# Two-layer attention-retention block, gated feed-forward layers and a four-branch token mixer

A Trainium2 kernel in Tile, and a series of changes to it. Each change is traced through the code, then its result is given.

The kernel keeps the activations as eight [128, 512] fp32 tiles `x`, channels on partitions, and runs two layers of attention and retention, feed-forward blocks and a mixer whose four kinds of branch are generators stepped by `MIX_ORDER`. Most projections go through `proj_cm` or `proj_tm`: weights and inputs are split into a high and a low fp32r part, and three matmuls per 128-row slice accumulate in one `mm` tile of `psm`. The RMS scale is taken from `sumsq_add`, which adds up the squares of the channel tiles, and `sum_tok`, which sums over channels with matmuls against `ones`; `bcast_tok` spreads the result over partitions and each projection of `z` is multiplied by the scale on its way out of PSUM. In `layer`, `ffn` and `mixer` the first two projections are issued before `sum_tok`, so that the tensor engine has work while the scale is computed. No semaphore is written by hand in the printed lines: recorded reads and writes of each tile give the waits, and a slot is released only after all accessors of its tile.

## The inputs

The reference program's inputs, by name, type and shape:

~~~text
x: float32 [1, 512, 1024]
positions: int32 [512]
norm_gain: float32 [2, 1024]
w_in: float32 [2, 1024, 4096]
w_out: float32 [2, 1024, 1024]
rel_bias: float32 [2, 8, 513]
final_gain: float32 [1024]
norm_ffn1_2: float32 [1, 1024]
ffn1_w_in_2: float32 [1, 1024, 5632]
ffn1_w_out_2: float32 [1, 2816, 1024]
norm_mix_2: float32 [1, 1024]
w_in_2: float32 [1, 1024, 3344]
w_out_2: float32 [1, 1024, 1024]
pool_w_2: float32 [1, 4, 64, 64]
pool_b_2: float32 [1, 256]
pool_scale_2: float32 [1, 256]
hgrn_lb_logits_2: float32 [1, 256]
hgrn_norm_2: float32 [1, 256]
rwkv_mu_2: float32 [1, 1024]
rwkv_w0_2: float32 [1, 256]
rwkv_w2_2: float32 [1, 64, 256]
rwkv_a0_2: float32 [1, 256]
rwkv_a2_2: float32 [1, 64, 256]
rwkv_g2_2: float32 [1, 128, 256]
rwkv_k_k_2: float32 [1, 256]
rwkv_k_a_2: float32 [1, 256]
rwkv_r_k_2: float32 [1, 256]
rwkv_ln_w_2: float32 [1, 256]
rwkv_ln_b_2: float32 [1, 256]
gla_w2_2: float32 [1, 16, 256]
gla_b_2: float32 [1, 256]
gla_norm_2: float32 [1, 256]
norm_ffn2_2: float32 [1, 1024]
ffn2_w_in_2: float32 [1, 1024, 5632]
ffn2_w_out_2: float32 [1, 2816, 1024]
norm_final_2: float32 [1024]
~~~

## The kernel

This version passes the check below. Parts that the changes do not touch are left out, as marked.

~~~python
from contextlib import ExitStack
import numpy as np
import concourse.bass as bass
import concourse.tile as tile
from concourse import mybir
F32 = mybir.dt.float32
F32R = mybir.dt.float32r
I32 = mybir.dt.int32
BF16 = mybir.dt.bfloat16
AF = mybir.ActivationFunctionType
ALU = mybir.AluOpType
AX = mybir.AxisListType
PSUM = bass.MemoryType.PSUM
T = 512
D = 1024
NT = T // 128
ND = D // 128
EPS = 1e-6
DFF = 2816
NFF = DFF // 128
NEG = -1e30
MAGIC = 12582912.0
NBT = 17
NBU = 15
MIX_ORDER = ("r0 g0 r0 g0 r0 g1 r0 g0 r0 g0 g1 r0 g0 r1 r0 g0 h r0 g1 r0 g1 r1 h r1 g1 r1 g1 "
             "h r1 h r1 p h p r1 h r1 h h r1 h h h h")
W_ORDER = (6, 7, 0, 1, 4, 5, 2, 3)
VEC_WIDTHS = [
# ... lines 29 to 32 left out
VEC = {}
# ... lines 34 to 37 left out
NVEC = _o
LEVELS = (64, 32, 16, 8, 4, 2, 1)
CST_WIDTHS = [("ident", 128), ("invf", 1), ("sgn", 1), ("mLQ", 128), ("m32", 64), ("m64", 64),
              ("pinv", 2), ("pcnt", 32)]
DEC_W = 4 * T
CST = {}
# ... lines 44 to 47 left out
NCST = _o
def constants():
# ... lines 50 to 52 left out
    c["invf"] = np.tile(inv.astype(np.float32), 2)[:, None]
# ... lines 54 to 65 left out
def level_masks():
    s = np.arange(128)[:, None]
    out = []
    for m in LEVELS:
        t = np.arange(128).reshape(-1, 2, m)[:, 1, :].reshape(1, 64)
        out.append((s // (2 * m) == t // (2 * m)) & (s % (2 * m) < m))
    return np.concatenate(out, axis=1).astype(np.float32)
def decay_table():
    p = np.arange(128)[:, None]
    j = np.arange(T)[None, :]
    dec = np.zeros((128, 4, T), np.float64)
    for h in range(4):
        g = 1.0 - 2.0 ** (-5.0 - h)
        dec[:, h] = g ** np.abs(j - p) * 128.0 ** -0.5 * ((j // 64) >= (p // 64))
    return dec.reshape(128, 4 * T).astype(np.float32)
# ... lines 81 to 93 left out
class Build:
    def __init__(self, tc, a, ctx, stop=None):
        self.tc, self.nc, self.a, self.ctx, self.stop = tc, tc.nc, a, ctx, stop
    def pool(self, name, bufs=1, space=None, ctx=None):
        kw = {"space": space} if space is not None else {}
        return (ctx or self.ctx).enter_context(self.tc.tile_pool(name=name, bufs=bufs, **kw))
    def setup(self):
# ... lines 101 to 112 left out
        for c in range(ND):
            t = self.xp.tile([128, T], F32, tag="x", name="x")
            nc.sync.dma_start(out=t, in_=self.a["xT"][c * 128:(c + 1) * 128, :])
            self.x.append(t)
        self.vec = p.tile([128, NVEC], F32, name="vec")
        nc.scalar.dma_start(out=self.vec, in_=self.a["vecs"])
        self.cst = p.tile([128, NCST], F32, name="cst")
        nc.scalar.dma_start(out=self.cst, in_=self.a["cst"])
        self.ones = p.tile([128, 128], F32, name="ones")
        nc.vector.memset(self.ones, 1.0)
        self.ident = self.C("ident")
    def C(self, n):
        o, w = CST[n]
        return self.cst[:, o:o + w]
    def V(self, n, i):
        o, _ = VEC[n]
        return self.vec[:, o + i:o + i + 1]
    def wunit(self, src, nk=ND, dst=None):
        nc = self.nc
        raw = self.wp.tile([128, 8, 128], F32, tag="wraw", name="wraw")
        nc.sync.dma_start(out=raw[:, :nk, :], in_=src.rearrange("(k p) n -> p k n", p=128))
        if dst is None:
            hi = self.wp.tile([128, 8, 128], F32R, tag="whi", name="whi")
            lo = self.wp.tile([128, 8, 128], F32R, tag="wlo", name="wlo")
        else:
            hi, lo = dst
        nc.scalar.copy(hi[:, :nk, :], raw[:, :nk, :])
        nc.vector.tensor_tensor(out=lo[:, :nk, :], in0=raw[:, :nk, :], in1=hi[:, :nk, :].bitcast(F32),
                                op=ALU.subtract)
        return hi, lo
    def split(self, src, pool, tag, scale=None, bufs=None):
        nc = self.nc
        kw = {} if bufs is None else {"bufs": bufs}
        hi = pool.tile([128, T], F32R, tag=tag + "h", name=tag + "h", **kw)
        lo = pool.tile([128, T], F32R, tag=tag + "l", name=tag + "l", **kw)
        if scale is None:
            nc.scalar.copy(hi, src)
            nc.vector.tensor_tensor(out=lo, in0=src, in1=hi.bitcast(F32), op=ALU.subtract)
        else:
            nc.scalar.activation(out=hi, in_=src, func=AF.Copy, scale=scale)
            nc.vector.scalar_tensor_tensor(out=lo, in0=src, scalar=scale, in1=hi.bitcast(F32),
                                           op0=ALU.mult, op1=ALU.subtract)
        return hi, lo
    def mm3(self, out, lh, ll, rh, rl, start, stop):
        mm = self.nc.tensor.matmul
        mm(out, lhsT=lh, rhs=rh, start=start, stop=False)
        mm(out, lhsT=lh, rhs=rl, start=False, stop=False)
        mm(out, lhsT=ll, rhs=rh, start=False, stop=stop)
    def proj_cm(self, src, z, order=range(ND)):
        hi, lo = self.wunit(src)
        ps = self.psm.tile([128, T], F32, tag="mm", name="mm")
        for i, k in enumerate(order):
            self.mm3(ps, hi[:, k, :], lo[:, k, :], z[k][0], z[k][1], i == 0, i == ND - 1)
        return ps
    def proj_tm(self, w, tt, z):
        ps = self.psm.tile([128, T], F32, tag="mm", name="mm")[:, :256]
        hi, lo = w
        s = slice(tt * 128, (tt + 1) * 128)
        for k in range(ND):
            self.mm3(ps, z[k][0][:, s], z[k][1][:, s], hi[:, k, :], lo[:, k, :], k == 0, k == ND - 1)
        return ps
    def rsqrt(self, m, n, k=""):
        nc = self.nc
        y = self.sm.tile([128, 16], F32, tag="rsy" + k, name="rsy")[:, :n]
        t = self.sm.tile([128, 16], F32, tag="rst" + k, name="rst")[:, :n]
        nc.vector.tensor_scalar(out=t.bitcast(I32), in0=m.bitcast(I32), scalar1=1, scalar2=None,
                                op0=ALU.logical_shift_right)
        nc.vector.tensor_scalar(out=y.bitcast(I32), in0=t.bitcast(I32), scalar1=-1.0,
                                scalar2=float(0x5F3759DF), op0=ALU.mult, op1=ALU.add)
        for _ in range(3):
            nc.vector.tensor_tensor(out=t, in0=y, in1=y, op=ALU.mult)
            nc.vector.scalar_tensor_tensor(out=t, in0=t, scalar=-0.5, in1=m, op0=ALU.mult, op1=ALU.mult)
            nc.vector.scalar_tensor_tensor(out=y, in0=t, scalar=1.5, in1=y, op0=ALU.add, op1=ALU.mult)
        return y
    def sumsq_add(self, st, src, scale=None):
        nc = self.nc
        if st.get("acc") is None:
            st["acc"] = self.tmp.tile([128, T], F32, tag="nacc", name="nacc", bufs=2)
            dst = st["acc"]
        else:
            dst = self.tmp.tile([128, T], F32, tag="nsq", name="nsq")
        kw = {} if scale is None else {"scale": scale}
        nc.scalar.activation(out=dst, in_=src, func=AF.Square, **kw)
        if dst is not st["acc"]:
            nc.vector.tensor_tensor(out=st["acc"], in0=st["acc"], in1=dst, op=ALU.add)
    def sum_tok(self, acc, n=NT):
        ps = self.psc.tile([128, T], F32, tag="c", name="c")
        for t in range(n):
            self.nc.tensor.matmul(ps[:, t:t + 1], lhsT=acc[:, t * 128:(t + 1) * 128],
                                  rhs=self.ones[:, 0:1], start=True, stop=True)
        return ps[:, :n]
    def mean_eps(self, sums, n, count, eps):
        m = self.sm.tile([128, 16], F32, tag="rsm", name="rsm")[:, :n]
        self.nc.vector.tensor_scalar(out=m, in0=sums, scalar1=1.0 / count, scalar2=eps,
                                     op0=ALU.mult, op1=ALU.add)
        return m
    def bcast_tok(self, r, pool, tag):
        nc = self.nc
        ps = pool.tile([128, T], F32, tag=tag, name="bc")
        for t in range(NT):
            dg = self.tmp.tile([128, 128], F32, tag="dg", name="dg", bufs=2)
            nc.vector.tensor_scalar(out=dg, in0=self.ident, scalar1=r[:, t:t + 1], scalar2=None,
                                    op0=ALU.mult)
            nc.tensor.matmul(ps[:, t * 128:(t + 1) * 128], lhsT=self.ones, rhs=dg, start=True, stop=True)
        return ps
    def zsplit(self, c, gain):
        return self.split(self.x[c], self.zp, f"z{c}", scale=gain)
    def tables(self):
        nc = self.nc
        self.decay = self.b1.tile([128, 4, T], F32, name="decay")
# ... lines 223 to 225 left out
        tl = lambda tag, name, dt=F32: b1.tile([128, T], dt, tag="g", name=name, bufs=8)
# ... lines 227 to 240 left out
        def frac(v):
            g.tensor_scalar(out=r, in0=v, scalar1=MAGIC, scalar2=-MAGIC, op0=ALU.add, op1=ALU.add)
            g.tensor_tensor(out=v, in0=v, in1=r, op=ALU.subtract)
        for part, n in ((ahi.bitcast(F32), 4), (alo, 3)):
            for c in turn_pieces()[:n]:
                g.tensor_scalar(out=y, in0=part, scalar1=c, scalar2=None, op0=ALU.mult)
                frac(y)
                g.tensor_tensor(out=tn, in0=tn, in1=y, op=ALU.add)
        for dst, off in ((self.sinT, 0.0), (self.cosT, 0.25)):
            g.tensor_scalar(out=y, in0=tn, scalar1=off, scalar2=None, op0=ALU.add)
            frac(y)
            g.tensor_scalar(out=y, in0=y, scalar1=0.49999997, scalar2=-0.49999997, op0=ALU.min, op1=ALU.max)
            nc.scalar.activation(out=dst, in_=y, func=AF.Sin, scale=2.0 * np.pi)
        g.tensor_scalar(out=self.sinT, in0=self.sinT, scalar1=self.C("sgn"), scalar2=None, op0=ALU.mult)
    def first_block(self):
        nc = self.nc
        with ExitStack() as ctx:
            b1 = self.pool("b1", 1, ctx=ctx)
            self.b1 = b1
            self.cosT = b1.tile([128, T], F32, name="cosT")
            self.sinT = b1.tile([128, T], F32, name="sinT")
            self.st = {}
            self.z = []
            for c in range(ND):
                self.sumsq_add(self.st, self.x[c])
                self.z.append(self.zsplit(c, self.V("gain0", c)))
            for l in range(2):
                self.layer(l)
    def layer(self, l):
        nc = self.nc
        b1 = self.b1
        z = self.z
        w_in = self.a["w_in"]
        first = {(g, 0): self.proj_cm(w_in[l, :, g * 512:g * 512 + 128], z) for g in (0, 1)}
        sums = self.sum_tok(self.st["acc"])
        rt = self.rsqrt(self.mean_eps(sums, NT, D, EPS), NT)
        rtm = b1.tile([128, NT], F32, tag="rtm", name="rtm", bufs=2)
        nc.vector.tensor_copy(out=rtm, in_=rt)
        bc = self.bcast_tok(rtm, self.psb, "b")
        R = b1.tile([128, T], F32, tag="R", name="R")
        nc.scalar.copy(R, bc)
        CR = b1.tile([128, T], F32, tag="CR", name="CR")
        SR = b1.tile([128, T], F32, tag="SR", name="SR")
        def col(g, u):
            c0 = g * 512 + u * 128
            return w_in[l, :, c0:c0 + 128]
        def scaled(g, u, scale, tag, bufs):
            ps = first.pop((g, u), None) or self.proj_cm(col(g, u), z)
            t = b1.tile([128, T], F32, tag=tag, name=tag, bufs=bufs)
            nc.vector.scalar_tensor_tensor(out=t, in0=ps, scalar=scale, in1=R, op0=ALU.mult, op1=ALU.mult)
            return t
        def rotated(g, u, tag):
            ps = self.proj_cm(col(g, u), z)
            t = b1.tile([128, T], F32, tag=tag, name=tag, bufs=3)
            s = b1.tile([128, T], F32, tag="s", name="s", bufs=4)
            nc.vector.tensor_tensor(out=t, in0=ps, in1=CR, op=ALU.mult)
            nc.vector.tensor_tensor(out=s[0:64, :], in0=ps[64:128, :], in1=SR[0:64, :], op=ALU.mult)
            nc.vector.tensor_tensor(out=s[64:128, :], in0=ps[0:64, :], in1=SR[64:128, :], op=ALU.mult)
            nc.gpsimd.tensor_tensor(out=t, in0=t, in1=s, op=ALU.add)
            return t
        def values(g, u):
            hi = b1.tile([128, 8, 256], F32R, tag="vhi", name="vhi")
            lo = b1.tile([128, 8, 256], F32R, tag="vlo", name="vlo")
            for j in range(2):
                cs = slice(128 * j, 128 * j + 128)
                self.wunit(col(g, 2 * u + j), dst=(hi[:, :, cs], lo[:, :, cs]))
            t = b1.tile([128, NT, 256], F32, tag="v", name="v", bufs=2)
            for tt in range(NT):
                ps = self.proj_tm((hi, lo), tt, z)
                nc.scalar.activation(out=t[:, tt, :], in_=ps, func=AF.Copy, scale=rtm[:, tt:tt + 1])
            return t
        def gate(g, u):
            t = scaled(g, u, 0.5, "g", 8)
            th = self.tmp.tile([128, T], F32, tag="th", name="th")
            nc.scalar.activation(out=th, in_=t, func=AF.Tanh)
            nc.vector.scalar_tensor_tensor(out=t, in0=th, scalar=1.0, in1=t, op0=ALU.add, op1=ALU.mult)
            return t
        def attention(p, q, k, v, g):
            po = self.psc.tile([128, T], F32, tag="c", name="po")
            bias = []
            for h in range(2):
                t = b1.tile([128, T], F32, tag="bias", name="bias", bufs=4)
# ... lines 323 to 325 left out
            for t in range(NT):
                n = 128 * (t + 1)
                pss = []
                for h in range(2):
                    hr = slice(64 * h, 64 * h + 64)
                    ps = self.psa.tile([128, T], F32, tag="a", name="s")[:, :n]
# ... lines 332 to 334 left out
                for h in range(2):
                    s = b1.tile([128, T], F32, tag="s", name="s", bufs=4)[:, :n]
                    mx = self.sm.tile([128, 4], F32, tag="mx", name="mx")
# ... lines 338 to 343 left out
                    pt = self.psb.tile([128, T], F32, tag="b", name="pt")[:, :n]
# ... lines 345 to 347 left out
                    pT = b1.tile([128, T], F32, tag="pT", name="pT", bufs=4)[:, :n]
# ... lines 349 to 357 left out
        def retention(h, q, k, v, g):
            po = self.psc.tile([128, T], F32, tag="c", name="po")
            vc = 128 * (h % 2)
            for kt in range(NT):
                n = T - 128 * kt
                ps = self.psa.tile([128, T], F32, tag="a", name="s")[:, :n]
                nc.tensor.matmul(ps, lhsT=k[:, kt * 128:(kt + 1) * 128], rhs=q[:, T - n:], start=True, stop=True)
                s = b1.tile([128, T], F32, tag="s", name="s", bufs=4)[:, :n]
# ... lines 366 to 368 left out
            sq = self.tmp.tile([128, T], F32, tag="nsq", name="nsq")
# ... lines 370 to 378 left out
        for p in range(8):
            if p < 4:
                q = scaled(0, p, 0.125, "q", 3)
                k = scaled(1, p, 1.0, "k", 3)
            else:
                if p == 4:
                    nc.gpsimd.tensor_tensor(out=CR, in0=self.cosT, in1=R, op=ALU.mult)
                    nc.gpsimd.tensor_tensor(out=SR, in0=self.sinT, in1=R, op=ALU.mult)
                q = rotated(4, p - 4, "q")
                k = rotated(5, p - 4, "k")
            if p % 2 == 0:
                v = values(2 if p < 4 else 6, (p % 4) // 2)
            g = gate(3 if p < 4 else 7, p % 4)
            y.append(g)
            if core is not None:
                core()
            if l == 0 and p == 1:
                self.tables()
            core = (lambda f=(attention if p < 4 else retention), a=(p % 4, q, k, v, g): f(*a))
        core()
        ys = [self.split(y[c], self.zp, f"z{c}") for c in range(ND)]
        self.st, self.st2, self.z = {}, {}, []
        for c in range(ND):
            ps = self.proj_cm(self.a["w_out"][l, :, c * 128:(c + 1) * 128], ys)
            nc.vector.tensor_tensor(out=self.x[c], in0=ps, in1=self.x[c], op=ALU.add)
            self.sumsq_add(self.st, self.x[c])
            if l == 1:
                self.sumsq_add(self.st2, self.x[c], self.V("final", c))
        for c in range(ND):
            self.z.append(self.zsplit(c, self.V("gain1", c) if l == 0 else self.fg[:, c:c + 1]))
    def ffn(self, w_in, w_out, first):
        nc = self.nc
        z = self.z
        with ExitStack() as ctx:
            fp = self.pool("ffn", 1, ctx=ctx)
            ahead = [self.proj_cm(w_in[:, o:o + 128], z) for o in (0, DFF)]
            sums = self.sum_tok(self.st["acc"])
            m1 = self.mean_eps(sums, NT, D, EPS)
            r1 = self.rsqrt(m1, NT)
            rr = r1
            if first:
                s2 = self.sum_tok(self.st2["acc"])
                m2 = self.sm.tile([128, 16], F32, tag="rsm", name="rsm")[:, :NT]
                nc.vector.tensor_tensor(out=m2, in0=s2, in1=r1, op=ALU.mult)
# ... lines 423 to 425 left out
                rr = self.sm.tile([128, 16], F32, tag="rr", name="rr")[:, :NT]
                nc.vector.tensor_tensor(out=rr, in0=r1, in1=r2, op=ALU.mult)
                bc1 = self.bcast_tok(r1, self.psb, "b")
                R1 = self.tmp.tile([128, T], F32, tag="nsq", name="R1")
                nc.scalar.copy(R1, bc1)
            bc = self.bcast_tok(rr, self.psb, "b")
            R = fp.tile([128, T], F32, name="R")
            nc.scalar.copy(R, bc)
            if first:
                for c in range(ND):
                    nc.vector.scalar_tensor_tensor(out=self.x[c], in0=self.x[c], scalar=self.V("final", c), in1=R1,
                                                   op0=ALU.mult, op1=ALU.mult)
            hs = []
            for u in range(NFF):
                pg = ahead.pop(0) if ahead else self.proj_cm(w_in[:, u * 128:(u + 1) * 128], z)
                a2 = self.tmp.tile([128, T], F32, tag="fa", name="fa")
                th = self.tmp.tile([128, T], F32, tag="th", name="th")
                nc.vector.scalar_tensor_tensor(out=a2, in0=pg, scalar=0.5, in1=R, op0=ALU.mult, op1=ALU.mult)
                nc.scalar.activation(out=th, in_=a2, func=AF.Tanh)
                pu = ahead.pop(0) if ahead else self.proj_cm(w_in[:, DFF + u * 128:DFF + (u + 1) * 128], z)
                nc.vector.scalar_tensor_tensor(out=th, in0=th, scalar=1.0, in1=a2, op0=ALU.add, op1=ALU.mult)
                nc.vector.scalar_tensor_tensor(out=a2, in0=pu, scalar=0.5, in1=R, op0=ALU.mult, op1=ALU.mult)
                nc.vector.tensor_tensor(out=a2, in0=a2, in1=th, op=ALU.mult)
                hs.append(self.split(a2, fp, f"h{u}"))
            self.st = {}
            for c in range(ND):
                ps = self.psm.tile([128, T], F32, tag="mm", name="mm")
# ... lines 453 to 458 left out
                nc.vector.tensor_tensor(out=self.x[c], in0=ps, in1=self.x[c], op=ALU.add)
                self.sumsq_add(self.st, self.x[c])
    def mixer(self):
        nc = self.nc
# ... lines 463 to 466 left out
        with ExitStack() as ctx:
            mp = self.pool("mix", 1, ctx=ctx)
            self.mp = mp
            def t(name, shape=(128, T), dt=F32):
                return mp.tile(list(shape), dt, tag="t", name=name, bufs=NBT)
            def u(name, shape=(128, T), dt=F32):
                return mp.tile(list(shape), dt, tag="u", name=name, bufs=NBU)
            def small(name, n):
                return mp.tile([128, n], F32, tag=name, name=name)
            xs = self.dp.tile([ND, 128, T], F32, name="xs")
            for c in range(ND):
                nc.gpsimd.dma_start(out=xs[c], in_=x[c])
            def yt(name):
                return self.xp.tile([128, T], F32, tag="x", name=name)
            w_in = a["w_in2"]
            ahead = {c0: self.proj_cm(w_in[:, c0:c0 + 128], z) for c0 in (2048, 2176)}
            sums = self.sum_tok(self.st["acc"])
            rt = self.rsqrt(self.mean_eps(sums, NT, D, EPS), NT)
            bc = self.bcast_tok(rt, self.psb, "b")
            R = self.tmp.tile([128, T], F32, tag="nacc", name="Rm")
            nc.scalar.copy(R, bc)
            wx = mp.tile([128, 256], F32, name="wx")
            nc.scalar.dma_start(out=wx[0:64, :], in_=a["rwkv_w2"])
            nc.scalar.dma_start(out=wx[64:128, :], in_=a["rwkv_a2"])
            wg2 = mp.tile([128, 256], F32, name="wg2")
            nc.scalar.dma_start(out=wg2, in_=a["rwkv_g2"])
            lnw = mp.tile([128, 256], F32, name="lnw")
            nc.scalar.dma_start(out=lnw, in_=bass.AP(tensor=a["ln_w_row"].tensor, offset=0, ap=[[0, 128], [1, 256]]))
            wl2 = mp.tile([128, 256], F32, name="wl2")
            nc.vector.memset(wl2[96:128, :], 0.0)
            nc.scalar.dma_start(out=wl2[112:128, :], in_=a["gla_w2"])
            pw = mp.tile([128, 2, 128], F32, name="pw")
# ... lines 499 to 502 left out
            lm = mp.tile([128, 64 * len(LEVELS)], mybir.dt.uint8, name="lm")
# ... lines 504 to 506 left out
            rs64 = mp.tile([128, T], BF16, name="rs64")
            nc.vector.memset(rs64, 1.0)
            nc.vector.memset(rs64.rearrange("p (n c) -> p n c", c=64)[:, :, 0:1], 0.0)
            rs128 = mp.tile([128, T], BF16, name="rs128")
# ... lines 511 to 517 left out
            for i in range(2):
                d = mp.tile([128, 2, 256], F32, name=f"xr{i}")
                nc.gpsimd.memset(d, 0.0)
                xr.append(d)
            def V(n):
                o, w = VEC[n]
                return self.vec[:, o:o + w]
            def affine(name, src, s1, s2):
                d = small(name, src.shape[1])
                nc.vector.tensor_scalar(out=d, in0=src, scalar1=s1, scalar2=s2, op0=mult, op1=add)
                return d
            om = affine("om", V("mu"), -1.0, 1.0)
            w0h = affine("w0h", V("w0"), 0.5, 0.0)
            a0h = affine("a0h", V("a0"), 0.5, 0.0)
            oka = affine("oka", V("k_a"), -1.0, 1.0)
            selrk = mp.tile([128, 2, 2], F32, name="selrk")
            for c in range(2):
                nc.vector.tensor_scalar(out=selrk[:, c, :], in0=sel, scalar1=self.V("r_k", c), scalar2=None, op0=mult)
            def scaled(c0, alloc, name, scale=1.0):
                ps = ahead.pop(c0, None) or self.proj_cm(w_in[:, c0:c0 + 128], z)
                d = alloc(name)
                if scale == 1.0:
                    nc.vector.tensor_tensor(out=d, in0=ps, in1=R, op=mult)
                else:
                    nc.vector.scalar_tensor_tensor(out=d, in0=ps, scalar=scale, in1=R, op0=mult, op1=mult)
                return d
            def silu_of(c0, alloc, name, scale):
                d = scaled(c0, alloc, name, 0.5 * scale)
                th = self.tmp.tile([128, T], F32, tag="th", name="th")
                nc.scalar.activation(out=th, in_=d, func=AF.Tanh, scale=1.0 / scale)
                nc.vector.scalar_tensor_tensor(out=d, in0=th, scalar=1.0, in1=d, op0=add, op1=mult)
                return d
            def tokens(src, alloc, name):
                ps = self.psc.tile([128, NT, 128], F32, tag="c", name="pv")
                for n in range(NT):
                    nc.tensor.transpose(ps[:, n, :], src[:, 128 * n:128 * n + 128], self.ident)
                d = alloc(name, (128, NT, 128))
                nc.scalar.copy(d, ps)
                return d
            def shifted(c0, i0, alloc, name):
                p = scaled(c0, alloc, name)
                m = self.tmp.tile([128, T], F32, tag="fa", name="fa")
                nc.vector.tensor_scalar(out=m, in0=p, scalar1=self.V("mu", i0), scalar2=None, op0=mult)
                nc.vector.scalar_tensor_tensor(out=p[:, 1:], in0=p[:, 1:], scalar=om[:, i0:i0 + 1],
                                               in1=m[:, :T - 1], op0=mult, op1=add)
                nc.vector.tensor_scalar(out=p[:, 0:1], in0=p[:, 0:1], scalar1=om[:, i0:i0 + 1],
                                        scalar2=None, op0=mult)
                return p
# ... lines 566 to 574 left out
            gl = [self.gla(e, c) for c in range(2)]
            hg = self.hgrn(e)
            po = self.pooling(e)
            def go(g, n=1):
                for _ in range(n):
                    r = next(g, None)
                    if r is not None:
                        y.update(r)
            for step in MIX_ORDER.split():
                go({"r0": rw[0], "r1": rw[1], "g0": gl[0], "g1": gl[1], "h": hg, "p": po}[step])
            for g in (*rw, *gl, hg, po):
                assert next(g, None) is None
            if self.stop == "mix":
# ... lines 588 to 590 left out
            sp = {c: self.split(y[c], self.zp, f"z{c}") for c in W_ORDER}
            self.st, self.z = {}, []
            for c in range(ND):
                x[c] = self.xp.tile([128, T], F32, tag="x", name="x")
                nc.gpsimd.dma_start(out=x[c], in_=xs[c])
            for c in range(ND):
                ps = self.proj_cm(a["w_out2"][:, c * 128:(c + 1) * 128], sp, W_ORDER)
                nc.vector.tensor_tensor(out=x[c], in0=ps, in1=x[c], op=add)
                self.sumsq_add(self.st, x[c])
    def rwkv(self, e, c):
        nc = self.nc
# ... lines 602 to 607 left out
        def psa(shape, name):
            return self.psa.tile([128, *shape], F32, tag="a", name=name)
# ... lines 610 to 639 left out
        rkk = t("rkk")
        nc.gpsimd.tensor_tensor(out=rkk, in0=rr, in1=k2, op=mult)
        ar = mp.tile([128, 2, T], F32, tag="t4", name="ar", bufs=3)
        nc.vector.tensor_tensor(out=ar[:, 0, :], in0=kk, in1=lw, op=mult)
# ... lines 644 to 659 left out
        sb = mp.tile([128, 16], F32, tag="sb", name="sb", bufs=2)
# ... lines 661 to 665 left out
        LQ = mp.tile([128, 8, 128], F32, tag="t4", name="LQ", bufs=3)
        nc.gpsimd.memset(zt, 0.0)
        Bt = t("Bt", (128, 8, 64))
        X, KV, MN = {}, {}, {}
        for tp in range(2):
            MN[tp] = t("MN", (128, 4, 128))
            pp = [psa((2, 256), "pLQ") for _ in range(2)]
            for i in range(2):
                tt = 2 * tp + i
                for cc in range(2):
                    tok = slice(tt * 128 + cc * 64, tt * 128 + cc * 64 + 64)
                    for q, src in enumerate((kk, k2)):
                        for h in range(2):
                            hr = slice(64 * h, 64 * h + 64)
                            nc.tensor.matmul(pp[h][64 * cc:64 * cc + 64, i, 128 * q:128 * q + 128],
                                             lhsT=src[hr, tok], rhs=ar[hr, :, tok], start=True, stop=True)
            for h in range(2):
                for i in range(2):
                    col = 2 * (2 * tp + i) + h
                    nc.vector.scalar_tensor_tensor(out=LQ[:, 4 * tp + 2 * i + h, :], in0=pp[h][:, i, 0:128],
                                                   scalar=sb[:, col:col + 1], in1=mLQ, op0=mult, op1=mult)
                nc.vector.tensor_tensor(out=MN[tp][:, h::2, :], in0=pp[h][:, :, 128:256],
                                        in1=mLQ.unsqueeze(1).to_broadcast([128, 2, 128]), op=mult)
        scr = self.dp.tile([8, 8, 16, 16], F32, tag="scr", name="scr", bufs=2)
        scr2 = self.dp.tile([8, 8, 16, 16], F32, tag="scr2", name="scr2", bufs=2)
# ... lines 691 to 694 left out
        dt_ = mp.tile([64, 16, 16], F32, tag="dt", name="dt", bufs=1)
        nc.sync.dma_start(out=dt_, in_=scr.rearrange("u i s t -> (u i) s t"))
        yield
        for tp in range(2):
# ... lines 699 to 717 left out
            nc.scalar.copy(X[tp][:, :, 64:128], ps)
        ps = psa((T,), "pg")
        nc.tensor.matmul(ps, lhsT=e["wg2"][:, cs], rhs=xg, start=True, stop=True)
        g = e["yt"]("gr")
        nc.scalar.copy(g, ps)
        def mm8(lhs, rhs, name):
            ps = psa((8, 64), name)
            for v in range(8):
                for cc in range(2):
                    r = slice(64 * cc, 64 * cc + 64)
                    nc.tensor.matmul(ps[r, v, :], lhsT=lhs(r, v, cc), rhs=rhs(r, v, cc), start=True, stop=True)
            return ps
# ... lines 730 to 736 left out
        zz = mp.tile([64, 16, 16], F32, tag="zz", name="zz", bufs=1)
        nc.vector.memset(zz, 0.0)
        nc.vector.memset(zz.rearrange("p a b -> p (a b)")[:, 0::17], 1.0)
        for r in range(1, 16):
            pr = self.tmp.tile([128, T], F32, tag="fa", name="pr")[0:64, :r * r].rearrange("p (a b) -> p a b", a=r)
# ... lines 742 to 752 left out
        for lev in range(2):
            psp = mm8(lambda r, v, cc: Lo[lev][r, v, :], lambda r, v, cc: zt[r, v, :], "pP")
            P = t("P", (128, 8, 64))
# ... lines 756 to 770 left out
        G, H = t("G", (128, 8, 64)), t("H", (128, 8, 64))
        RH = mp.tile([128, 2, T], F32, tag="t4", name="RH", bufs=3)
        nc.gpsimd.memset(RH[64:128, 0, :], 0.0)
        nc.gpsimd.memset(RH[0:64, 1, :], 0.0)
        for cc in range(2):
# ... lines 776 to 778 left out
            for tt in range(NT):
                for h in range(2):
# ... lines 781 to 783 left out
                    KVu = KV[tt // 2][:, tt % 2, :]
                    nc.tensor.matmul(pg[o, tt, 0:64], lhsT=Xu[r, v, 0:64], rhs=Bt[r, 2 * tt + h, :],
                                     start=True, stop=True)
                    nc.tensor.matmul(pg[o, tt, 64:128], lhsT=KVu[r, 64 * h:64 * h + 64],
                                     rhs=KVu[r, 128 + 64 * h:192 + 64 * h], start=True, stop=False)
                    nc.tensor.matmul(pg[o, tt, 64:128], lhsT=Bt[r, 2 * tt + h, :], rhs=Xu[r, v, 64:128],
                                     start=False, stop=True)
                    nc.tensor.matmul(pr[o, tt, :], lhsT=Xu[r, v, 0:64], rhs=LQ[r, 2 * tt + h, 64:128],
                                     start=True, stop=True)
            nc.scalar.copy(G[:, cc::2, :], pg[:, :, 0:64])
            nc.scalar.copy(H[:, cc::2, :], pg[:, :, 64:128])
            rv_ = lambda ap: ap.rearrange("p (t q k) -> p t q k", q=2, k=64)[:, :, cc, :]
            for h in range(2):
# ... lines 797 to 799 left out
        S = t("S", (128, 8, 64))
# ... lines 801 to 811 left out
        for tt in range(NT):
# ... lines 813 to 826 left out
            st = self.sm.tile([128, 2, 6], F32, tag="bst", name="bst")
            mv = self.sm.tile([128, 2, 2], F32, tag="bmv", name="bmv")
            for h in range(2):
                nc.vector.bn_stats(out=st[:, h, :], in_=po[:, h, :])
                nc.vector.bn_aggr(out=mv[:, h, :], in_=st[:, h, :])
            m = self.sm.tile([128, 16], F32, tag="rsm", name="rsm")[:, :2]
            nc.vector.tensor_scalar(out=m, in0=mv[:, :, 1], scalar1=64e-5, scalar2=None, op0=add)
            rs = self.rsqrt(m, 2)
            on = mp.tile([128, 128], F32, tag="on", name="on", bufs=2)
# ... lines 836 to 849 left out
    def gla_core(self, e, q, k, lf, v, finish):
# ... lines 851 to 853 left out
        sc = mp.tile([128, 4, 2, 128], F32, tag="sc", name="sc", bufs=2)
        b = lf
        nc.vector.tensor_tensor_scan(out=b, data0=e["rs128"], data1=lf, initial=0.0, op0=mult, op1=add)
        qk = u("qk")
        nc.gpsimd.tensor_tensor(out=qk, in0=q, in1=k, op=mult)
        ps = self.psc.tile([128, 8], F32, tag="c", name="pd")
        for n in range(NT):
            nc.tensor.matmul(ps[:, 2 * n:2 * n + 2], lhsT=qk[:, 128 * n:128 * n + 128], rhs=sel, start=True, stop=True)
        d = self.sm.tile([128, 8], F32, tag="dgs", name="dgs")
# ... lines 863 to 869 left out
        el = self.sm.tile([128, 4], F32, tag="el", name="el")
# ... lines 871 to 878 left out
        ps = self.psc.tile([128, 3, 128], F32, tag="c", name="pkt")
# ... lines 880 to 883 left out
        ps = self.psc.tile([128, 3, 64], F32, tag="c", name="pkv")
# ... lines 885 to 888 left out
        S = u("S", (128, 3, 128))
        nc.gpsimd.memset(S, 0.0)
        for h in range(2):
            o = slice(64 * h, 64 * h + 64)
# ... lines 893 to 897 left out
        for li, m in enumerate(LEVELS):
# ... lines 899 to 912 left out
            pp = self.psb.tile([128, 4, 2, 64], F32, tag="b", name="psc")
            for n in range(4):
                nc.tensor.matmul(pp[:, n], lhsT=xx[:, 128 * n:128 * n + 128], rhs=yr[:, :, 64 * n:64 * n + 64],
                                 start=True, stop=True)
            ov = sc.rearrange("p n h (g w m) -> p (n h) g w m", w=2, m=m)[:, :, :, 1, :]
            dv = pp.rearrange("p n h (g m) -> p (n h) g m", m=m)
            mv = e["lm"][:, 64 * li:64 * li + 64].rearrange("p (g m) -> p g m", m=m).unsqueeze(1).to_broadcast([128, 8, nb, m])
            nc.vector.copy_predicated(out=ov, mask=mv, data=dv)
# ... lines 921 to 923 left out
        for n in range(NT):
            po = self.psc.tile([128, 128], F32, tag="c", name="po")
            if n:
                nc.tensor.matmul(po, lhsT=qb[:, 128 * n:128 * n + 128], rhs=S[:, n - 1, :], start=True, stop=False)
            for h in range(2):
                o = slice(64 * h, 64 * h + 64)
                nc.tensor.matmul(po[:, o], lhsT=sc[:, n, h, :], rhs=v[:, n, o], start=(n == 0), stop=(n == 0 or h == 1))
            finish(n, po)
    def to_channels(self, on, g, gain, n):
        nc = self.nc
        ps = self.psc.tile([128, 128], F32, tag="c", name="pt")
        nc.tensor.transpose(ps, on, self.ident)
        gs = g[:, 128 * n:128 * n + 128]
        nc.vector.scalar_tensor_tensor(out=gs, in0=ps, scalar=gain, in1=gs, op0=ALU.mult, op1=ALU.mult)
    def gla(self, e, c):
# ... lines 939 to 941 left out
        if c == 0:
            ps = self.proj_cm(e["w_in"][:, 3216:3344], z)
            ga = u("ga")
            nc.vector.tensor_tensor(out=ga[96:128, :], in0=ps[96:128, :], in1=e["R"][96:128, :], op=mult)
            e["ga"] = ga
        ps = self.psc.tile([128, T], F32, tag="c", name="pz")
        nc.tensor.matmul(ps, lhsT=e["wl2"][96:128, 128 * c:128 * c + 128], rhs=e["ga"][96:128, :], start=True, stop=True)
        zz = self.tmp.tile([128, T], F32, tag="fa", name="zz")
# ... lines 950 to 956 left out
        nc.vector.scalar_tensor_tensor(out=mn, in0=zz, scalar=-1.0 / 16.0, in1=mn, op0=mult, op1=add)
        q = e["scaled"](2304 + 128 * c, u, "gq", 0.125)
        k = e["scaled"](2560 + 128 * c, u, "gk")
        yield
        vT = e["scaled"](2816 + 128 * c, u, "gv")
        v = e["tokens"](vT, u, "gvt")
        g = e["silu_of"](3072 + 128 * c, e["yt"], "gg", 1.0)
        yield
        def finish(n, po):
            sq = self.tmp.tile([128, T], F32, tag="nsq", name="nsq")[:, 0:128]
            nc.scalar.activation(out=sq, in_=po, func=AF.Square)
            m = self.sm.tile([128, 16], F32, tag="rsm2", name="rsm")[:, :2]
            nc.vector.tensor_reduce(out=m, in_=sq.rearrange("p (h k) -> p h k", h=2), axis=AX.X, op=add)
            nc.vector.tensor_scalar(out=m, in0=m, scalar1=1.0 / 64, scalar2=EPS, op0=mult, op1=add)
            r = self.rsqrt(m, 2, "2")
            on = mp.tile([128, 128], F32, tag="on2", name="on", bufs=2)
            nc.vector.tensor_tensor(out=on.rearrange("p (h k) -> p h k", h=2),
                                    in0=po.rearrange("p (h k) -> p h k", h=2),
                                    in1=r.unsqueeze(2).to_broadcast([128, 2, 64]), op=mult)
            self.to_channels(on, g, self.V("gla_norm", c), n)
        yield from self.gla_core(e, q, k, mn, v, finish)
        yield {6 + c: g}
    def hgrn(self, e):
# ... lines 980 to 982 left out
        V = e["V"]
# ... lines 984 to 996 left out
        for c in range(2):
            f = e["scaled"](512 + 128 * c, u, "hf")
            l2 = u("lf")
            nc.vector.tensor_scalar(out=f, in0=f, scalar1=-80.0, scalar2=None, op0=ALU.max)
# ... lines 1001 to 1007 left out
            l1 = self.tmp.tile([128, T], F32, tag="fa", name="l1")
            nc.vector.tensor_scalar(out=l1, in0=f, scalar1=2.0 ** -60, scalar2=None, op0=ALU.max)
            nc.scalar.activation(out=l1, in_=l1, func=AF.Ln)
            nc.vector.tensor_tensor(out=l2, in0=l2, in1=l1, op=add)
            nc.vector.tensor_scalar(out=f, in0=f, scalar1=-1.0, scalar2=1.0, op0=mult, op1=add)
            q = e["silu_of"](256 + 128 * c, u, "hq", 0.125)
            yield
            vT = e["scaled"](768 + 128 * c, u, "hv")
            v = e["tokens"](vT, u, "hvt")
            d = e["scaled"](1024 + 128 * c, e["yt"], "hg", 0.5)
            nc.scalar.activation(out=d, in_=d, func=AF.Tanh)
            nc.vector.tensor_scalar(out=d, in0=d, scalar1=0.5, scalar2=0.5, op0=mult, op1=add)
            gt.append(d)
            yield
            o = u("ho", (128, NT, 128))
            o_sb.append(o)
            def finish(n, po):
                nc.scalar.copy(o[:, n, :], po)
                sq = self.tmp.tile([128, T], F32, tag="nsq", name="nsq")[:, 0:128]
                nc.scalar.activation(out=sq, in_=po, func=AF.Square, accum_out=ssq[:, 4 * c + n:4 * c + n + 1])
# ... lines 1028 to 1037 left out
    def pooling(self, e):
# ... lines 1039 to 1041 left out
        out = {}
        g = nc.gpsimd
        def window(dst, src, k, rows=slice(0, 128)):
            g.tensor_copy(out=dst[rows, 0:k], in_=src[rows, 0:k])
            g.tensor_tensor(out=dst[rows, k:], in0=src[rows, k:], in1=src[rows, :T - k], op=add)
        for c in range(2):
            p = e["scaled"](128 * c, e["yt"], "pp")
            s1, s2 = u("s1"), u("s2")
            lo, hi = slice(0, 64), slice(64, 128)
            window(s1, p, 1)
            if c == 1:
                window(s2, s1, 2)
                window(s1, s2, 4)
            w = 2 if c == 0 else 8
            window(s2, s1, w, hi)
            g.tensor_copy(out=s2[lo], in_=s1[lo])
# ... lines 1058 to 1062 left out
            pm = self.psc.tile([128, T], F32, tag="c", name="pm")
# ... lines 1064 to 1067 left out
    def finish(self):
        nc = self.nc
        sums = self.sum_tok(self.st["acc"])
        r = self.rsqrt(self.mean_eps(sums, NT, D, EPS), NT)
        bc = self.bcast_tok(r, self.psb, "b")
        R = self.tmp.tile([128, T], F32, tag="fa", name="R")
        nc.scalar.copy(R, bc)
        for c in range(ND):
            nc.vector.scalar_tensor_tensor(out=self.x[c], in0=self.x[c], scalar=self.V("final2", c), in1=R,
                                           op0=ALU.mult, op1=ALU.mult)
        self.dump()
    def zs(self, name):
        self.z = [self.zsplit(c, self.V(name, c)) for c in range(ND)]
    def dump(self):
        for c in range(ND):
            self.nc.sync.dma_start(out=self.a["out"][c * 128:(c + 1) * 128, :], in_=self.x[c])
    def run(self):
# ... lines 1085 to 1088 left out
        self.fg = self.pers.tile([128, 8], F32, name="fg")
# ... lines 1090 to 1106 left out
def build(tc, a, stop=None):
    with ExitStack() as ctx:
        Build(tc, a, ctx, stop).run()
def prep(i):
    f = {n: np.asarray(v) for n, v in i.items()}
    def col(v):
        return v.reshape(-1, 128).T
    two = lambda n: f[n + "_2"][0]
    vecs = [col(f["norm_gain"][0]), col(f["norm_gain"][1]), col(f["final_gain"]), col(two("norm_ffn1")),
            col(two("norm_mix")), col(two("norm_ffn2")), col(f["norm_final_2"])]
    vecs += [col(two(n)) for n in ("pool_b", "pool_scale", "hgrn_lb_logits", "hgrn_norm", "rwkv_mu", "rwkv_w0",
                                   "rwkv_a0", "rwkv_k_k", "rwkv_k_a", "rwkv_r_k", "rwkv_ln_w", "rwkv_ln_b",
                                   "gla_b", "gla_norm")]
# ... lines 1120 to 1124 left out
    d["decay"] = decay_table()
    d["w_in"] = f["w_in"]
    d["w_out"] = f["w_out"]
    off = np.arange(128)[:, None] - np.arange(T)[None, :] + (T - 128)
    d["relb"] = f["rel_bias"][:, :, np.clip(off, -256, 256) + 256]
    d["w_in2"] = two("w_in")
    d["w_out2"] = two("w_out")
    for n in ("pool_w", "rwkv_w2", "rwkv_a2", "rwkv_g2", "gla_w2"):
# ... lines 1133 to 1140 left out
def kernel(**inputs):
    import concourse.bacc as bacc
    from concourse.bass_utils import run_bass_kernel_spmd
    nc = bacc.Bacc("TRN2", target_bir_lowering=False, num_devices=1)
    arrays = prep(inputs)
    a = {n: nc.dram_tensor("in_" + n, v.shape, mybir.dt.from_np(v.dtype), kind="ExternalInput").ap()
         for n, v in arrays.items()}
    a["out"] = nc.dram_tensor("out_x", (D, T), F32, kind="ExternalOutput").ap()
    with tile.TileContext(nc) as tc:
        build(tc, a)
    r = run_bass_kernel_spmd(nc, [{"in_" + n: v for n, v in arrays.items()}], core_ids=[0])
    return np.ascontiguousarray(r.results[0]["out_x"].T)[None]
~~~

## The check

Each version is built for the chip and then run in the instruction-level simulator with its race detector on. The run must end, and the outputs must be finite and agree with the reference within bounds. A version can fail by a data race (a PSUM bank conflict among them), a semaphore race, a deadlock, NaN or inf, wrong values, a read of memory that it has not written, or a refusal by the build. The simulator fills memory that was never written with NaN and refuses most reads of bytes that still belong to an earlier tile. Tile gives a tile its slot at its first write; tiles of one tag take their slots in the order in which the code first writes them, while other ready work may be reordered; a deadlock over slots is found when the kernel is built.

## Change 1, to the kernel above

~~~diff
--- before.py
+++ after.py
@@ -194,7 +194,7 @@
         kw = {} if scale is None else {"scale": scale}
         nc.scalar.activation(out=dst, in_=src, func=AF.Square, **kw)
         if dst is not st["acc"]:
-            nc.vector.tensor_tensor(out=st["acc"], in0=st["acc"], in1=dst, op=ALU.add)
+            nc.gpsimd.tensor_tensor(out=st["acc"], in0=st["acc"], in1=dst, op=ALU.add)
     def sum_tok(self, acc, n=NT):
         ps = self.psc.tile([128, T], F32, tag="c", name="c")
         for t in range(n):
@@ -271,7 +271,6 @@
         b1 = self.b1
         z = self.z
         w_in = self.a["w_in"]
-        first = {(g, 0): self.proj_cm(w_in[l, :, g * 512:g * 512 + 128], z) for g in (0, 1)}
         sums = self.sum_tok(self.st["acc"])
         rt = self.rsqrt(self.mean_eps(sums, NT, D, EPS), NT)
         rtm = b1.tile([128, NT], F32, tag="rtm", name="rtm", bufs=2)
@@ -285,7 +284,7 @@
             c0 = g * 512 + u * 128
             return w_in[l, :, c0:c0 + 128]
         def scaled(g, u, scale, tag, bufs):
-            ps = first.pop((g, u), None) or self.proj_cm(col(g, u), z)
+            ps = self.proj_cm(col(g, u), z)
             t = b1.tile([128, T], F32, tag=tag, name=tag, bufs=bufs)
             nc.vector.scalar_tensor_tensor(out=t, in0=ps, scalar=scale, in1=R, op0=ALU.mult, op1=ALU.mult)
             return t
@@ -411,7 +410,6 @@
         z = self.z
         with ExitStack() as ctx:
             fp = self.pool("ffn", 1, ctx=ctx)
-            ahead = [self.proj_cm(w_in[:, o:o + 128], z) for o in (0, DFF)]
             sums = self.sum_tok(self.st["acc"])
             m1 = self.mean_eps(sums, NT, D, EPS)
             r1 = self.rsqrt(m1, NT)
@@ -437,12 +435,12 @@
                                                    op0=ALU.mult, op1=ALU.mult)
             hs = []
             for u in range(NFF):
-                pg = ahead.pop(0) if ahead else self.proj_cm(w_in[:, u * 128:(u + 1) * 128], z)
+                pg = self.proj_cm(w_in[:, u * 128:(u + 1) * 128], z)
                 a2 = self.tmp.tile([128, T], F32, tag="fa", name="fa")
                 th = self.tmp.tile([128, T], F32, tag="th", name="th")
                 nc.vector.scalar_tensor_tensor(out=a2, in0=pg, scalar=0.5, in1=R, op0=ALU.mult, op1=ALU.mult)
                 nc.scalar.activation(out=th, in_=a2, func=AF.Tanh)
-                pu = ahead.pop(0) if ahead else self.proj_cm(w_in[:, DFF + u * 128:DFF + (u + 1) * 128], z)
+                pu = self.proj_cm(w_in[:, DFF + u * 128:DFF + (u + 1) * 128], z)
                 nc.vector.scalar_tensor_tensor(out=th, in0=th, scalar=1.0, in1=a2, op0=ALU.add, op1=ALU.mult)
                 nc.vector.scalar_tensor_tensor(out=a2, in0=pu, scalar=0.5, in1=R, op0=ALU.mult, op1=ALU.mult)
                 nc.vector.tensor_tensor(out=a2, in0=a2, in1=th, op=ALU.mult)
@@ -479,7 +477,6 @@
             def yt(name):
                 return self.xp.tile([128, T], F32, tag="x", name=name)
             w_in = a["w_in2"]
-            ahead = {c0: self.proj_cm(w_in[:, c0:c0 + 128], z) for c0 in (2048, 2176)}
             sums = self.sum_tok(self.st["acc"])
             rt = self.rsqrt(self.mean_eps(sums, NT, D, EPS), NT)
             bc = self.bcast_tok(rt, self.psb, "b")
@@ -534,7 +531,7 @@
             for c in range(2):
                 nc.vector.tensor_scalar(out=selrk[:, c, :], in0=sel, scalar1=self.V("r_k", c), scalar2=None, op0=mult)
             def scaled(c0, alloc, name, scale=1.0):
-                ps = ahead.pop(c0, None) or self.proj_cm(w_in[:, c0:c0 + 128], z)
+                ps = self.proj_cm(w_in[:, c0:c0 + 128], z)
                 d = alloc(name)
                 if scale == 1.0:
                     nc.vector.tensor_tensor(out=d, in0=ps, in1=R, op=mult)
~~~

The change issues the accumulation in `sumsq_add` from `nc.gpsimd` instead of `nc.vector` and drops the projections that `layer`, `ffn` and `mixer` computed ahead of `sum_tok`. Two things are to be checked: whether every operand of the moved add lies in SBUF and is ordered against its `nc.scalar` writer and `sum_tok` reader, and whether each consumer of `first` or `ahead` now computes the same columns itself.

`st["acc"]` and `dst` are both tiles of `self.tmp`, and `sum_tok` hands the accumulator to the tensor engine as `lhsT`, an operand read from SBUF. All operands of the add therefore lie in SBUF, which matters because the Trainium skill's page "PSUM — Partial Sum Buffer" gives GpSimd no access to PSUM. Of ND = 8 calls in a chain, the first squares straight into the accumulator and skips the add; the other seven write `dst` on `nc.scalar` and add it. The add reads `dst`, and the matmuls of `sum_tok` read what the seventh add wrote, so both edges become semaphore waits across the engines.

`first` held columns `g * 512:g * 512 + 128` for g = 0 and 1, which `col(g, 0)` also names. `ahead` in `ffn` held 0:128 and 2816:2944, the slices of `pg` and `pu` at u = 0. In `mixer`, `scaled` slices `c0:c0 + 128`, covering 2048 and 2176. Each call passes the same local `z`, whose slots are released only after these later matmuls. Every consumer gets the same columns of the same input.

Verdict: it passes the check.

Result: the version passed the check.

## Change 2, to the kernel above

~~~diff
--- before.py
+++ after.py
@@ -534,7 +534,7 @@
             for c in range(2):
                 nc.vector.tensor_scalar(out=selrk[:, c, :], in0=sel, scalar1=self.V("r_k", c), scalar2=None, op0=mult)
             def scaled(c0, alloc, name, scale=1.0):
-                ps = ahead.pop(c0, None) or self.proj_cm(w_in[:, c0:c0 + 128], z)
+                ps = self.proj_cm(w_in[:, c0:c0 + 128], z)
                 d = alloc(name)
                 if scale == 1.0:
                     nc.vector.tensor_tensor(out=d, in0=ps, in1=R, op=mult)
~~~

The change makes `scaled` in `mixer` compute every projection with `self.proj_cm`, while the line that fills `ahead` for columns 2048 and 2176 stays. Two things are to be checked: whether the `mm` slots of `psm` written for `ahead` come free for later `proj_cm` calls, and whether `z` still holds the mixer's input when those two columns are projected inside `scaled`.

The `ahead` line still calls `self.proj_cm` for 2048 and 2176. Each call writes one `mm` tile of 512 fp32 per partition, 2 KiB, with 8 trips of `mm3`, 24 matmuls. `start` is true on the first alone, and by the Trainium skill's page "PSUM — Partial Sum Buffer" that clears the written-bits of its own bank only, so no other group is disturbed. With the pop gone from `scaled`, the accessors left are these 24 matmuls. The release follows the last of them and waits for no vector read, so both slots pass on to later `proj_cm` calls.

`ahead` and `scaled` both pass the local `z` of `mixer`, and for c0 = 2048 `scaled` slices 2048:2176, the columns that `ahead` projected. The `z{c}` tags are written by `sp = {c: self.split(y[c], self.zp, f"z{c}") for c in W_ORDER}`, which stands after the asserts that every generator has ended. Those writes get a slot of the earlier `z` tiles only after its release, hence after every matmul reading them. The change costs 48 redundant matmuls and alters no value.

Verdict: it passes the check.

Result: the version passed the check.

## Change 3, to the kernel above

~~~diff
--- before.py
+++ after.py
@@ -285,7 +285,7 @@
             c0 = g * 512 + u * 128
             return w_in[l, :, c0:c0 + 128]
         def scaled(g, u, scale, tag, bufs):
-            ps = first.pop((g, u), None) or self.proj_cm(col(g, u), z)
+            ps = self.proj_cm(col(g, u), z)
             t = b1.tile([128, T], F32, tag=tag, name=tag, bufs=bufs)
             nc.vector.scalar_tensor_tensor(out=t, in0=ps, scalar=scale, in1=R, op0=ALU.mult, op1=ALU.mult)
             return t
~~~

The change makes `scaled` in `layer` call `self.proj_cm` for every projection, while the line that builds `first` for groups 0 and 1 stays. Two things are to be checked: whether the `mm` slots of `psm` written for `first` are released to the later `proj_cm` calls in both layers, and whether the `q` and `k` of `p == 0` receive the same columns of `w_in` projected from `z`.

`first` calls `self.proj_cm` for g = 0 and 1 on each of the two trips of `for l in range(2)`: four `mm` tiles in all, each written by 8 x 3 = 24 matmuls. `scaled` no longer takes them, so the accessors left are those matmuls, and the release of a slot waits for no vector read. The next projection, for `q = scaled(0, p, 0.125, "q", 3)`, takes a slot that is free or released by these matmuls; its reader waits for `R`, which is built through `psc` and `psb` and needs no `mm` slot. No circle closes in either layer.

At p = 0, `col(0, 0)` is `w_in[l, :, 0:128]` and `col(1, 0)` is `w_in[l, :, 512:640]`, the slices that `first` uses. Both projections read the list bound by `z = self.z` on entry. The `z{c}` tags are rewritten by `ys = [self.split(y[c], self.zp, f"z{c}") for c in range(ND)]`, after the last `core()`, and those writes get a slot of the old tiles only after the matmuls that read it. `q` and `k` hold the same products, computed a second time.

Verdict: it passes the check.

Result: the version passed the check.

## Change 4, on top of change 1

~~~diff
--- before.py
+++ after.py
@@ -271,6 +271,7 @@
         b1 = self.b1
         z = self.z
         w_in = self.a["w_in"]
+        first = {(g, 0): self.proj_cm(w_in[l, :, g * 512:g * 512 + 128], z) for g in (0, 1)}
         sums = self.sum_tok(self.st["acc"])
         rt = self.rsqrt(self.mean_eps(sums, NT, D, EPS), NT)
         rtm = b1.tile([128, NT], F32, tag="rtm", name="rtm", bufs=2)
@@ -410,6 +411,7 @@
         z = self.z
         with ExitStack() as ctx:
             fp = self.pool("ffn", 1, ctx=ctx)
+            ahead = [self.proj_cm(w_in[:, o:o + 128], z) for o in (0, DFF)]
             sums = self.sum_tok(self.st["acc"])
             m1 = self.mean_eps(sums, NT, D, EPS)
             r1 = self.rsqrt(m1, NT)
@@ -477,6 +479,7 @@
             def yt(name):
                 return self.xp.tile([128, T], F32, tag="x", name=name)
             w_in = a["w_in2"]
+            ahead = {c0: self.proj_cm(w_in[:, c0:c0 + 128], z) for c0 in (2048, 2176)}
             sums = self.sum_tok(self.st["acc"])
             rt = self.rsqrt(self.mean_eps(sums, NT, D, EPS), NT)
             bc = self.bcast_tok(rt, self.psb, "b")
@@ -531,7 +534,7 @@
             for c in range(2):
                 nc.vector.tensor_scalar(out=selrk[:, c, :], in0=sel, scalar1=self.V("r_k", c), scalar2=None, op0=mult)
             def scaled(c0, alloc, name, scale=1.0):
-                ps = self.proj_cm(w_in[:, c0:c0 + 128], z)
+                ps = ahead.pop(c0, None) or self.proj_cm(w_in[:, c0:c0 + 128], z)
                 d = alloc(name)
                 if scale == 1.0:
                     nc.vector.tensor_tensor(out=d, in0=ps, in1=R, op=mult)
~~~

The change adds the early projections `first` in `layer` and `ahead` in `ffn` and `mixer`, and lets only the mixer's `scaled` take its projection from `ahead`. Two things are to be checked: whether the `mm` slots of `psm` written for `first` and the `ahead` of `ffn` come free for later `proj_cm` calls, and whether the mixer's `ahead` tiles keep their contents until `scaled` reads them.

`first` writes two `mm` tiles per layer, and `ahead` in `ffn` two per call, each with ND = 8 trips of `mm3`, 24 matmuls. In the version it starts from, `scaled` of `layer` calls `self.proj_cm(col(g, u), z)` and the `ffn` loop projects both `pg` and `pu`, so these tiles have their matmuls as accessors and no vector reader. A slot's release follows the last matmul, and later `proj_cm` calls get it.

In `mixer` each `ahead` tile has one accessor more, the multiply by `R` in `scaled`. The slot passes to no other `mm` tile until that multiply has read it, so the contents stand. `ahead.pop(c0, None)` selects by column, so 2048 yields columns 2048:2176 whatever the order of calls. The multiply waits for `R`, made by `sum_tok` in `psc` and `bcast_tok` in `psb`, neither of which takes an `mm` slot. The mixer's lines now match the kernel at the top, so its `mm` tiles are requested in that kernel's order, and the `ffn` tiles before them are released by their own matmuls or reads.

Verdict: it passes the check.

Result: the version passed the check.

## Change 5, to the kernel above

~~~diff
--- before.py
+++ after.py
@@ -442,7 +442,7 @@
                 th = self.tmp.tile([128, T], F32, tag="th", name="th")
                 nc.vector.scalar_tensor_tensor(out=a2, in0=pg, scalar=0.5, in1=R, op0=ALU.mult, op1=ALU.mult)
                 nc.scalar.activation(out=th, in_=a2, func=AF.Tanh)
-                pu = ahead.pop(0) if ahead else self.proj_cm(w_in[:, DFF + u * 128:DFF + (u + 1) * 128], z)
+                pu = self.proj_cm(w_in[:, DFF + u * 128:DFF + (u + 1) * 128], z)
                 nc.vector.scalar_tensor_tensor(out=th, in0=th, scalar=1.0, in1=a2, op0=ALU.add, op1=ALU.mult)
                 nc.vector.scalar_tensor_tensor(out=a2, in0=pu, scalar=0.5, in1=R, op0=ALU.mult, op1=ALU.mult)
                 nc.vector.tensor_tensor(out=a2, in0=a2, in1=th, op=ALU.mult)
~~~

The change makes the loop in `ffn` compute `pu` with `self.proj_cm` in every iteration, while `pg` still pops from `ahead`, which is filled with two projections. Two things are to be checked: whether each tile that `pg` takes from `ahead` holds the columns of `w_in` belonging to that `u`, and whether the `mm` slots of `psm` suffice while an entry of `ahead` waits to be read.

`ahead = [self.proj_cm(w_in[:, o:o + 128], z) for o in (0, DFF)]` holds entry 0, gate columns 0:128, and entry 1, columns 2816:2944, which are the up columns of u = 0. At u = 0 `pg` pops entry 0, which fits. `pu` then projects 2816:2944 afresh and leaves entry 1 in the list. At u = 1 the list is not empty, so `pg` pops entry 1: columns 2816:2944 where 128:256 belong. `a2` and `th` are built from it, while `pu` correctly covers 2944:3072. `hs[1]` is therefore half the SiLU of unit 0's up projection times unit 1's up projection, wrong in 128 of 2816 hidden channels for every token. From u = 2 on the list is empty and `pg` is right again.

While entry 1 waits, entry 0 is read by the first `a2` multiply, which needs only `R`, and `pu` of u = 0 can take its slot. Two `mm` tiles are live, as when `ahead` is filled, and entry 1 keeps its contents. Nothing stalls; one of the 22 hidden units is simply unrelated data, and finite but wrong values reach `self.x[c]`.

Verdict: it gives wrong values.

Result: the version gave wrong values.

~~~text
output 0 (1, 512, 1024): relative error 1.277e-01 (under 2e-2 is asked for); farthest at (0, 1, 455): 0.2234705686569214 for -0.6344360709190369
~~~
